# A change to a kernel

A Trainium2 kernel in raw Bass. Each change is traced through the code before it is run; then its result is given, and at the end why.

## The inputs

From the reference program:

~~~python
D_MODEL = 1024
BATCH = 1
SEQ = 256
DEPTH = 2
N_MEM = 256
N_MIXERS = 2
D_MIX = D_MODEL
ML_HEADS = 4
ML_HEAD_DIM = 192
ML_WIDTH = ML_HEADS * ML_HEAD_DIM
ML_CHUNK = 64
RG_WIDTH = 768
RG_BLOCKS = 8
RG_BLOCK_DIM = RG_WIDTH // RG_BLOCKS
RG_CONV = 4
RG_C = 8.0
XA_HEADS = 4
XA_HEAD_DIM = 64
XA_WIDTH = XA_HEADS * XA_HEAD_DIM
PEER_HEADS = 8
PEER_KEYS = 128
PEER_EXPERTS = PEER_KEYS * PEER_KEYS
PEER_HALF = 128
PEER_QDIM = 2 * PEER_HALF
PEER_TOPK = 16
PEER_TOK_BLOCK = 128
DN_ALPHA = (2 * DEPTH) ** 0.25
DN_BETA = (8 * DEPTH) ** -0.25
LN_EPS = 1e-5
N_A = (DEPTH + 1) // 2
N_B = DEPTH // 2
ML_IN = 4 * ML_WIDTH + 2 * ML_HEADS + XA_WIDTH
RG_IN = 2 * RG_WIDTH + XA_WIDTH
N_MIXERS_2 = 4
D_FF = 2816
EPS = 1e-6
S5_GROUP = 16
S5_GROUPS = D_MODEL // S5_GROUP
S5_STATE = 64
DT_MIN = 1e-3
DT_MAX = 1e-1
CONV_W = 31
GM_CHUNK = 128
GM_E = 2 * D_MODEL
GM_HEADS = 8
HEAD_DIM = 64
AT_HEADS = D_MODEL // HEAD_DIM
PATTERNS = ((128, 1), (512, 4), (2048, 16))
BLOCK = 128
def setup_inputs(seed=0):
    out = dict(first_inputs(seed))
    for name, value in second_inputs(seed + 1).items():
        if name != "x":
            out[name + "_2"] = value
    return out
def setup_inputs(seed=0):
    import zlib
    import numpy as np
    out = dict(_drawn_inputs(seed))
    spreads = {}
    factors = {'mlstm_norm_g': 8.0,
     'rglru_conv_b': 5.814,
     'rglru_b_a': 43.955,
     'rglru_b_x': 24.697,
     'peer_w_q': 5.595,
     'peer_subkeys': 5.583,
     'peer_u': 6.181,
     'peer_v': 5.592,
     's5_a_re_2': 200.0,
     's5_b_glu_2': 8.0,
     'cv_b_in_2': 8.0,
     'cv_dw_b_2': 5.117,
     'cv_ln_b_2': 8.0,
     'cv_b_out_2': 6.207,
     's5_a_im_2': 26.712,
     's5_log_dt_2': 28.576,
     's5_b_re_2': 37.168,
     's5_b_im_2': 36.848,
     's5_c_re_2': 37.264,
     's5_c_im_2': 37.32}
    for name, (base, spread) in spreads.items():
        noise = np.random.default_rng([zlib.crc32(name.encode()), seed]).standard_normal(out[name].shape)
        drawn = base * np.exp(spread * noise) if base else spread * noise
        out[name] = __import__('jax').numpy.asarray(drawn.astype(out[name].dtype))
    for name, factor in factors.items():
        out[name] = (out[name] * factor).astype(out[name].dtype)
    return out
~~~

## The kernel

This version passes the check below. Parts that the changes do not touch are left out, as marked.

~~~python
from contextlib import ExitStack
import numpy as np
import concourse.bass as bass
from concourse import mybir
ACT = mybir.ActivationFunctionType
ALU = mybir.AluOpType
AX = mybir.AxisListType.X
F32 = mybir.dt.float32
F32R = mybir.dt.float32r
U32 = mybir.dt.uint32
P = 128
S = 256
TT = S // P
D = 1024
KD = D // P
DEPTH = 2
ALPHA = (2 * DEPTH) ** 0.25
# ... lines 18 to 27 left out
PR_HEADS, PR_K = 8, 16
PR_KEYS = 128
FF = 2816
FF_T = FF // P
S5_J = 32
# ... lines 33 to 36 left out
BANKS = 4
HI_SLOTS = 6
U_SLOTS = V_SLOTS = 8
# ... lines 40 to 42 left out
        self.who, self.found, self.n = who, found, 0
    def step(self, label=None):
        self.n += 1
        if label is not None:
            self.found[label] = (self.who, self.n)
        return 1
def weight_plan(A):
# ... lines 50 to 52 left out
    def rows(name, w, r0, k, p=P):
# ... lines 54 to 65 left out
    def ffn(l, s):
# ... lines 67 to 69 left out
        for c in range(FF_T // 2):
            rows(f"w2.{l}{s}.{c}", A["ffn_w2_2"][l, s // 2], 256 * c, 2)
# ... lines 72 to 84 left out
    plan.append(("r.a", A["rglru_w_a"][0].rearrange("g i j -> i g j"), RG_D, RG_B, RG_D))
    plan.append(("r.i", A["rglru_w_x"][0].rearrange("g i j -> i g j"), RG_D, RG_B, RG_D))
# ... lines 87 to 91 left out
    for l in range(DEPTH):
        ffn(l, 0)
        if l == 0:
# ... lines 95 to 98 left out
            for c in range(4):
                rows(f"s.out{c}", A["s5_w_out_2"][0], 256 * c, 2)
        else:
            for c in range(4):
                columns(f"c.a{c}", A["cv_w_in_2"][0], 256 * c, 256)
                columns(f"c.g{c}", A["cv_w_in_2"][0], D + 256 * c, 256)
            for c in range(4):
                rows(f"c.out{c}", A["cv_w_out_2"][0], 256 * c, 2)
        ffn(l, 2)
    return plan
def slots_of(names, slots, start, fixed=()):
    at, last, fills = start, {}, {}
    place = {}
    for name in names:
        if (name[:3] == "w1." or name in ("s.in0", "c.a0")) and at % 2:
            at += 1
        for first, slot in fixed:
            while name == first and at % slots != slot:
                at += 1
        n = at % slots
        fills[n] = fills.get(n, 0) + 1
        place[name] = (n, fills[n], last.get(n))
        last[n] = name
        at += 1
    return place
def row_plan(A):
    g = [("mnorm", A["mlstm_norm_g"][0])]
    for i in range(DEPTH):
        g += [(f"ln1g{i}", A["ln1_g"][i]), (f"ln1b{i}", A["ln1_b"][i]), (f"ln2g{i}", A["ln2_g"][i]), (f"ln2b{i}", A["ln2_b"][i])]
    for l in range(DEPTH):
# ... lines 129 to 134 left out
COL_PRE, COL_D, COL_GLU, COL_BIN, COL_DWB, COL_LNG, COL_LNB = 0, 48, 56, 64, 80, 88, 96
COL_ROWS = 104
RG_CB, RG_BA, RG_BX, RG_LAM = 32, 40, 48, 56
def build(nc, A, out, known):
    found = {}
# ... lines 140 to 146 left out
    with ctx:
        base = {}
        def sb(name, shape, dt=F32):
            base[name] = -(-nc.sbuf_base // 32) * 32
            return ctx.enter_context(nc.sbuf_tensor(name, shape, dt))
        def over(name, which, at, *shape):
            return nc.alloc_sbuf_tensor_at(name, [P, *shape], F32R, offset=base[which] + 4 * at)
        names = (["pe_steps", "act_steps", "dve_steps", "pool_steps", "params", "tokens", "memory", "stored"]
                 + [f"weights{i}" for i in range(RING)] + [f"rows{i}" for i in range(ROWS)]
                 + [f"u_rows{i}" for i in range(U_SLOTS)] + [f"v_rows{i}" for i in range(V_SLOTS)]
                 + ["s5_b", "s5_c"])
        sems = {n: ctx.enter_context(nc.semaphore(n)) for n in names}
        pe_steps, act_steps, dve_steps, pool_steps, params, tokens, memory, stored, s5_b, s5_c = (
            sems[n] for n in ("pe_steps", "act_steps", "dve_steps", "pool_steps", "params", "tokens", "memory", "stored", "s5_b", "s5_c"))
        def by(label):
            who, n = known[label] if known is not None else ("pe_steps", 1)
            return sems[who], n
        def count_of(label):
            return by(label)[1]
        def landed(name, label):
            n = found.get(("count", name), 0) + 16
# ... lines 168 to 171 left out
        x_tok = sb("x_tok", [P, TT, D])
        x_fm = sb("x_fm", [P, KD, S])
        mix_fm = sb("mix_fm", [P, RG_B + 2, S])
        rowb = sb("rowb", [P, ROWS, D])
        k_mem = sb("k_mem", [P, DEPTH, 2, S])
        v_mem = sb("v_mem", [P, DEPTH, TT, XA_W])
# ... lines 178 to 182 left out
        skT = sb("skT", [P, 2 * DEPTH, PR_KEYS])
        mask32 = sb("mask32", [P, 32])
        iota16 = sb("iota16", [P, PR_K])
        stat = sb("stat", [P, 64])
        arena = sb("arena", [P, ARENA])
        ps = ctx.enter_context(nc.psum_tensor("ps", [P, BANKS, 512], F32))
        acc = ctx.enter_context(nc.psum_tensor("acc", [P, 2 * TT, 512], F32))
        def area(at, *shape):
            n = int(np.prod(shape))
            assert at + n <= ARENA, (at, shape)
            v = arena[:, at:at + n]
            if len(shape) == 2:
                v = v.rearrange("p (a b) -> p a b", b=shape[1])
            elif len(shape) == 3:
                v = v.rearrange("p (a b c) -> p a b c", b=shape[1], c=shape[2])
            elif len(shape) == 4:
                v = v.rearrange("p (a b c d) -> p a b c d", b=shape[1], c=shape[2], d=shape[3])
            return v
        def x_tile(t, k):
            return x_tok[:, t, 128 * k:128 * k + 128]
        block = ctx.enter_context(nc.Block())
        TE = Steps("pe_steps", found)
        AC = Steps("act_steps", found)
        VE = Steps("dve_steps", found)
# ... lines 207 to 209 left out
        tiles, tile_bank = [], {}
        def open_tile(name):
            i = len(tiles)
            if i >= BANKS:
                pe.wait_ge(*by("read " + tiles[i - BANKS]))
# ... lines 215 to 220 stand in the diff
        def chunk(name, e=None):
            _, _, p, k, n = chunks[chunk_at[name]]
            slot, fill, _ = ring_at[name]
            if e is not None:
                engine_of[e.who].wait_ge(sems[f"weights{slot}"], 16 * fill)
            return ring[0:p, slot, 0:k * n].rearrange("p (k n) -> p k n", k=k)
        def mm(o, l, r, first, last):
            return pe.matmul(o, l, r, start=first, stop=last)
# ... lines 229 to 235 left out
        def act_split(name):
            slot, fill, _ = ring_at[name]
            last = hi_at[name][2]
            if last is not None:
                act.wait_ge(pe_steps, count_of("used " + last))
            act.wait_ge(sems[f"weights{slot}"], 16 * fill)
            act.copy(parts(name)[0], flat(name, ring, slot)).then_inc(act_steps, AC.step("hi " + name))
        def dve_split(name):
            slot, fill, _ = ring_at[name]
            hi, lo = parts(name)
            dve.wait_ge(act_steps, count_of("hi " + name))
            dve.wait_ge(sems[f"weights{slot}"], 16 * fill)
            dve.tensor_tensor(lo, flat(name, ring, slot), hi.bitcast(F32), ALU.subtract).then_inc(dve_steps, VE.step("lo " + name))
# ... lines 249 to 258 left out
        def mm3(o, left, right, first, last):
            mm(o, left[0], right[0], first, False)
            mm(o, left[0], right[1], False, False)
            return mm(o, left[1], right[0], False, last)
        def row(name, e):
            i = rows_at[name]
            engine_of[e.who].wait_ge(sems[f"rows{i % ROWS}"], 16 * (i // ROWS + 1))
# ... lines 266 to 288 left out
        def release(name):
            found[f"used {name}"] = (TE.who, TE.n)
# ... lines 291 to 367 left out
        def act_attention_exps(i, p_of, heads):
            for h in heads:
                act.wait_ge(dve_steps, count_of(f"xmax{i}.{h}"))
                o = tile_of(AC, f"xs{i}.{h}")
                for t in range(TT):
                    act.activation(p_of(h)[:, t, :], o[:, 256 * t:256 * t + 256], ACT.Exp,
                                           bias=stat[:, 2 * h + t:2 * h + t + 1], scale=XA_DH ** -0.5,
# ... lines 375 to 381 left out
        def act_attention_out(i, m0):
            for pair in range(2):
                o = tile_of(AC, f"xo{i}.{pair}")
                act.copy(mix_fm[:, m0 + pair, :], o[:, 0:256]).then_inc(act_steps, AC.step(f"read xo{i}.{pair}"))
            found[f"xa{i} ready"] = (AC.who, AC.n)
# ... lines 387 to 392 stand in the diff
            for h in range(2):
                dve.bn_stats(ln_bn[:, t, h, :], x_tok[:, t, 512 * h:512 * h + 512]).then_inc(dve_steps, VE.step())
        def dve_ln_centred(t, g):
            dve.scalar_tensor_tensor(x_tok[:, t, :], x_tok[:, t, :], ln_ag[:, t, 0:1], row(g, VE), ALU.subtract, ALU.mult).then_inc(
                dve_steps, VE.step(f"row {g}"))
        def dve_ln_scaled(t, b, label):
            dve.scalar_tensor_tensor(x_tok[:, t, :], x_tok[:, t, :], ln_std[:, t:t + 1], row(b, VE), ALU.mult, ALU.add).then_inc(
                dve_steps, VE.step(label))
        def dve_mix_ln(i, t):
            g, b = f"ln1g{i}", f"ln1b{i}"
            dve.wait_ge(pe_steps, count_of(f"acc mix{i}.{t}"))
            dve_ln_sum(t)
# ... lines 405 to 414 left out
            dve.wait_ge(dve_steps, VE.n)
            dve_ln_scaled(t, b, f"x xp{i}.{t}")
            dve.wait_ge(dve_steps, VE.n)
            found[f"row {b}"] = (VE.who, VE.n)
# ... lines 419 to 426 stand in the diff
                dve_ln_stats(t)
                dve.wait_ge(dve_steps, VE.n)
                dve.bn_aggr(ln_ag[:, t, :], ln_bn[:, t, :, :].rearrange("p a b -> p (a b)")).then_inc(dve_steps, VE.step())
                dve.wait_ge(dve_steps, VE.n)
# ... lines 431 to 433 left out
            else:
# ... lines 435 to 441 left out
                found[f"x {('xrt', 'ffn00')[i]}.{t}"] = (VE.who, VE.n)
# ... lines 443 to 446 left out
        def x_transposed(name, e, out_of, scale=None, func=None):
            for c in range(KD // 2):
                who = (AC, VE)[c % 2]
                if who is not e:
                    continue
                o = tile_of(e, f"{name}.{c}")
                if scale is None:
                    dst = out_of[:, 2 * c:2 * c + 2, :].rearrange("p a b -> p (a b)")
                    ins = act.copy(dst, o) if e is AC else dve.tensor_copy(dst, o)
                    ins.then_inc(sems[e.who], e.step(f"read {name}.{c}"))
                else:
                    for k in range(2):
                        dst, sc = out_of[:, 2 * c + k, :], scale[:, 2 * c + k:2 * c + k + 1]
                        if e is AC:
                            ins = act.activation(dst, o[:, 256 * k:256 * k + 256], ACT.Copy, scale=sc)
                        else:
                            ins = dve.tensor_scalar(dst, o[:, 256 * k:256 * k + 256], sc, None, ALU.mult)
                        ins.then_inc(sems[e.who], e.step(f"read {name}.{c}"))
# ... lines 465 to 468 left out
        st_k = area(608, 2 * DEPTH, P)
        st_dt = area(1120, 2)
        st_d = area(1122, 32)
        mem_tok, mem_fm = area(2048, TT, D), area(23952, KD, S)
        def sp_inputs():
            nc.sync.dma_start(mem_tok, A["mem"][0].rearrange("(t p) d -> p t d", p=P)).then_inc(memory, landed("memory", "mem loaded"))
        def sp_weights():
            for i, (name, src, p, k, n) in enumerate(chunks):
                if i == 2:
                    nc.sync.dma_start(x_tok[:, :, :], A["x"][0].rearrange("(t p) d -> p t d", p=P)).then_inc(tokens, landed("tokens", "x loaded"))
                    nc.sync.wait_ge(memory, count_of("mem loaded"))
                slot, _, last = ring_at[name]
                if last is not None:
                    nc.sync.wait_ge(pe_steps, count_of("used " + last))
                nc.sync.dma_start(ring[0:p, slot, 0:k * n].rearrange("p (k n) -> p k n", k=k), src).then_inc(sems[f"weights{slot}"], landed(f"weights{slot}", f"chunk {name}"))
# ... lines 484 to 526 left out
        def dve_setup():
# ... lines 528 to 535 left out
            dve.tensor_copy(iota16[:, :], iota_i[:, 0:PR_K]).then_inc(dve_steps, VE.step())
# ... lines 537 to 672 left out
        def act_mlstm():
# ... lines 674 to 677 left out
            act.activation(g_e[0:4, :], g_e[0:4, :], ACT.Exp, scale=-1.0).then_inc(act_steps, AC.step())
# ... lines 679 to 681 left out
            for c in (1, 3, 5):
# ... lines 683 to 685 left out
                if c == 1:
                    act.wait_ge(dve_steps, count_of("guard sum"))
                    act.activation(g_e[0:4, :], g_e[0:4, :], ACT.Exp, scale=-1.0).then_inc(act_steps, AC.step("gates done"))
# ... lines 689 to 719 left out
        def dve_mlstm():
# ... lines 721 to 752 left out
            def value_chunk(c):
                o = tile_of(VE, f"m.{6 + c}").rearrange("p (t n) -> p t n", t=TT)
                at = 256 * c
                while at < 256 * c + 256:
# ... lines 757 to 820 left out
        u_ring, v_ring = area(0, U_SLOTS, D), area(8192, V_SLOTS, D)
        qT = area(20480, 2, 2, S)
        sc = area(16384, TT, 2 * PR_HEADS * PR_KEYS)
        diag = area(23952, PR_K, P)
# ... lines 825 to 827 left out
        sv, si_u, si_f = small(21784, 2, 2, PR_K), small(21848, 2, 2, PR_K), small(21912, 2, 2, PR_K)
        cand, eq = small(21976, 1, PR_K, PR_K)[0], area(22232, 2 * PR_K, PR_K)
        fv, fi = small(22744, 2, PR_K), small(22776, 2, PR_K)
        ab_u, ab_f, ids = area(22808, 2, PR_K), area(22840, 2, PR_K), area(22872, 2, PR_K)
        ix = small(22904, 4, PR_K)
# ... lines 833 to 838 stand in the diff
                    ins = mm(o[:, 256 * (t - ts[0]) + 128 * half:256 * (t - ts[0]) + 128 * half + 128],
                             qT[:, h % 2, half, tokens_of(t)], skT[:, 2 * i + half, :], True, True)
            return ins
        def pe_head_of_tile(i, h, t):
            w = chunk(f"wq{i}.{h}", TE)
# ... lines 844 to 852 left out
        def pe_peer(i):
# ... lines 854 to 868 left out
            for j in range(NJ):
                t = j // PR_HEADS
                if j == PR_HEADS:
                    pe.wait_ge(dve_steps, count_of(f"u used {PR_K * (NJ * i + j) - 1}"))
                for k in range(PR_K):
                    if j == 0 and k == 8:
                        query(2)
                        query_scores(2)
                    if j + 3 < PR_HEADS and k == (4 if j else 10):
                        query(j + 3)
                    if j + 3 < PR_HEADS and k == (10 if j else 14):
                        query_scores(j + 3)
# ... lines 881 to 900 stand in the diff
                act.wait_ge(dve_steps, count_of(f"nmax {i}.{j}"))
                act.activation(ex[b], fv[b], ACT.Exp, bias=nmx[b], accum_out=sm[b]).then_inc(act_steps, AC.step(f"ex {i}.{j}"))
            def read_head_of_tile(h, t):
                o = tile_of(AC, f"pq{i}.{h}.{t}")
                act.copy(qT[:, h, :, tokens_of(t)], o[:, 0:256].rearrange("p (a n) -> p a n", a=2)).then_inc(act_steps, AC.step(f"read pq{i}.{h}.{t}"))
                o = tile_of(AC, f"ps{i}.{h}.{t}")
                act.copy(sc[:, t, 256 * h:256 * h + 256], o[:, 0:256]).then_inc(act_steps, AC.step(f"read ps{i}.{h}.{t}"))
            for t in range(TT):
# ... lines 909 to 915 left out
                act_plain(f"xp{i}", t)
                for h in range(2 - t):
                    read_head_of_tile(h, t)
            def read_head(h):
                o = tile_of(AC, f"pq{i}.{h}")
                act.copy(qT[:, h % 2, :, :].rearrange("p a b -> p (a b)"), o).then_inc(act_steps, AC.step(f"read pq{i}.{h}"))
                o = tile_of(AC, f"ps{i}.{h}")
                act.copy(sc[:, :, 256 * h:256 * h + 256], o.rearrange("p (t n) -> p t n", t=TT)).then_inc(act_steps, AC.step(f"read ps{i}.{h}"))
            for j in range(NJ):
# ... lines 925 to 938 stand in the diff
                    numerators(1)
                if j + 3 < PR_HEADS:
                    read_head(j + 3)
                    if j == 1:
                        read_head_of_tile(1, 1)
                    if j + 3 == PR_HEADS - 1:
# ... lines 945 to 950 stand in the diff
            dve.wait_ge(dve_steps, VE.n)
            dve.max_index(out_i[:, a], out_v[:, a], s).then_inc(dve_steps, VE.step())
            dve.wait_ge(dve_steps, VE.n)
            dve.match_replace(s, out_v[:, a], s, NEG).then_inc(dve_steps, VE.step())
# ... lines 955 to 959 left out
        def dve_select(i, j):
            t, h, b = j // PR_HEADS, j % PR_HEADS, j % 2
            if h < 2:
                dve.wait_ge(act_steps, count_of(f"read ps{i}.{h}.{t}"))
            elif t == 0:
                dve.wait_ge(act_steps, count_of(f"read ps{i}.{h}"))
            for p in range(2):
                dve_topk(sv[b][:, p, :], si_u[b][:, p, :].bitcast(U32), sc[:, t, 256 * h + 128 * p:256 * h + 128 * p + 128])
            dve.tensor_scalar(si_f[b][:, 0, :], si_u[b][:, 0, :].bitcast(U32), float(PR_KEYS * i), None, ALU.add).then_inc(dve_steps, VE.step())
            dve.tensor_copy(si_f[b][:, 1, :], si_u[b][:, 1, :].bitcast(U32)).then_inc(dve_steps, VE.step())
            dve.tensor_tensor(cand, sv[b][:, 0, :].unsqueeze(2).to_broadcast([P, PR_K, PR_K]),
                                     sv[b][:, 1, :].unsqueeze(1).to_broadcast([P, PR_K, PR_K]), ALU.add).then_inc(dve_steps, VE.step())
            dve.wait_ge(dve_steps, VE.n)
            if j >= 2:
                dve.wait_ge(act_steps, count_of(f"ex {i}.{j - 2}"))
            dve_topk(fv[b], fi[b].bitcast(U32), cand.rearrange("p a b -> p (a b)"))
            dve.tensor_scalar(nmx[b], fv[b][:, 0:1], -1.0, None, ALU.mult).then_inc(dve_steps, VE.step(f"nmax {i}.{j}"))
            dve.tensor_scalar(ab_u[:, 0, :].bitcast(U32), fi[b].bitcast(U32), 4, None, ALU.logical_shift_right).then_inc(dve_steps, VE.step())
            dve.tensor_scalar(ab_u[:, 1, :].bitcast(U32), fi[b].bitcast(U32), 15, None, ALU.bitwise_and).then_inc(dve_steps, VE.step())
            dve.wait_ge(dve_steps, VE.n)
            dve.tensor_copy(ab_f, ab_u.bitcast(U32)).then_inc(dve_steps, VE.step())
            dve.wait_ge(dve_steps, VE.n)
            dve.tensor_tensor(eq, ab_f.rearrange("p a b -> p (a b)").unsqueeze(2).to_broadcast([P, 2 * PR_K, PR_K]),
                                     iota16[:, :].unsqueeze(1).to_broadcast([P, 2 * PR_K, PR_K]), ALU.is_equal).then_inc(dve_steps, VE.step())
            dve.wait_ge(dve_steps, VE.n)
            eq4 = eq.rearrange("p (a b) c -> p a b c", a=2)
            dve.tensor_tensor(eq4, eq4, si_f[b].unsqueeze(2).to_broadcast([P, 2, PR_K, PR_K]), ALU.mult).then_inc(dve_steps, VE.step())
            dve.wait_ge(dve_steps, VE.n)
            dve.tensor_reduce(ids.rearrange("p a b -> p (a b)"), eq, AX, ALU.add).then_inc(dve_steps, VE.step())
            dve.wait_ge(dve_steps, VE.n)
            if j >= 4:
                dve.wait_ge(pe_steps, count_of(f"v used {PR_K * (NJ * i + j - 4) + PR_K - 1}"))
            dve.scalar_tensor_tensor(ix[j % 4].bitcast(U32), ids[:, 0, :], float(PR_KEYS), ids[:, 1, :], ALU.mult, ALU.add).then_inc(dve_steps, VE.step(f"ix {i}.{j}"))
            dve.wait_ge(dve_steps, VE.n)
        def x_row(t):
            return (acc[:, 2:4, :] if t == 0 else ps[:, 0:2, :]).rearrange("p a b -> p (a b)")
        def act_x_row(i, t):
# ... lines 997 to 1000 left out
            for half in range(2):
                act.copy(x_row(t)[:, 512 * half:512 * half + 512], x_tok[:, t, 512 * half:512 * half + 512]).then_inc(act_steps, AC.step(f"x row {i}.{t}"))
        def dve_dots(i, j, k0, k1):
            t, b = j // PR_HEADS, j % 2
            if k0 == 0 and j >= 2:
                dve.wait_ge(act_steps, count_of(f"gelu {i}.{j - 2}"))
            if k0 == 0 and j % PR_HEADS == 0:
                dve.wait_ge(act_steps, count_of(f"x row {i}.{t}"))
            for k in range(k0, k1):
                g = PR_K * (NJ * i + j) + k
                dve.wait_ge(sems[f"u_rows{g % U_SLOTS}"], 16 * (g // U_SLOTS + 1))
                r = u_ring[:, g % U_SLOTS, :]
                dve.tensor_tensor_reduce(r, r, x_row(t), 1.0, 0.0, ALU.mult, ALU.add, dots[b][:, k:k + 1]).then_inc(dve_steps, VE.step(f"u used {g}"))
            found[f"dots {i}.{j}{coef_part(j, k1 - 1)[1]}"] = (VE.who, VE.n)
        def dve_coef(i, j, k=0):
            b = j % 2
            picks, part = coef_part(j, k)
            if k == 0:
                dve.wait_ge(act_steps, count_of(f"ex {i}.{j}"))
                dve.reciprocal(sm[b], sm[b]).then_inc(dve_steps, VE.step())
                dve.wait_ge(dve_steps, VE.n)
            dve.wait_ge(act_steps, count_of(f"gelu {i}.{j}{part}"))
            if j >= 2:
                dve.wait_ge(act_steps, count_of(f"diag {i}.{j - 2}.{PR_K - 1}"))
# ... lines 1025 to 1056 stand in the diff
        u_table, v_table = (A[n].rearrange("l e d -> (l e) d") for n in ("peer_u", "peer_v"))
        def pool_peer(i):
            def gather(j, k, ring_, sem_, slots, used, table):
                g = PR_K * (NJ * i + j) + k
                if g >= slots:
                    pool.wait_ge(*by(f"{used} used {g - slots}"))
                pool.indirect_dma_start(ring_[:, g % slots, :], None, table,
                                                  bass.IndirectOffsetOnAxis(ix[j % 4][:, k:k + 1].bitcast(U32), 0),
                                                  element_offset=0).then_inc(sems[f"{sem_}{g % slots}"], landed(f"{sem_}{g % slots}", f"{sem_} {g}"))
            def values(j, k):
# ... lines 1067 to 1070 left out
                at = PR_K * (j - 1) + k
                if j < NJ - 1:
                    return [at]
                if j == NJ - 1:
                    first = PR_K * (j - 1)
# ... lines 1076 to 1079 left out
            for j in range(NJ + 1):
                if j < NJ:
                    pool.wait_ge(dve_steps, count_of(f"ix {i}.{j}"))
                for k in range(PR_K):
                    if j < NJ:
                        gather(j, k, u_ring, "u_rows", U_SLOTS, "u", u_table)
                    for v in values(j, k):
                        gather(v // PR_K, v % PR_K, v_ring, "v_rows", V_SLOTS, "v", v_table)
# ... lines 1088 to 1091 left out
        def pe_rglru():
            for c in range(4):
                w = chunk(f"r.x{c}", TE)
                if c == 0:
                    pe_token_halves("xrt", "r.x0", lambda half: w[:, :, half * RG_D:half * RG_D + RG_D], RG_D)
# ... lines 1097 to 1121 left out
        def act_rglru():
            R = slice(0, RG_D)
            act.wait_ge(dve_steps, count_of("abs lam"))
            act.activation(sp_c[R, 1, :], sp_c[R, 1, :], ACT.Exp, scale=-1.0).then_inc(act_steps, AC.step())
# ... lines 1126 to 1133 left out
            for b in range(RG_B):
                act.activation(a_t[R, b, :], r_g[R, b, :], ACT.Exp, scale=sp_c[R, 2, b:b + 1]).then_inc(act_steps, AC.step())
                act.activation(th[R, b, :], r_g[R, b, :], ACT.Tanh, scale=sp_c[R, 3, b:b + 1]).then_inc(act_steps, AC.step())
# ... lines 1137 to 1139 left out
            act.activation(l1[R, :, :], l1[R, :, :], ACT.Exp, scale=-0.5).then_inc(act_steps, AC.step())
            act.wait_ge(act_steps, AC.n)
            act.activation(th[R, :, :], th[R, :, :], ACT.Sqrt, scale=2.0).then_inc(act_steps, AC.step("sqrt parts"))
# ... lines 1143 to 1191 left out
        hn = area(0, TT, D)
# ... lines 1193 to 1203 left out
        def acc_rows(t):
            return acc[:, 2 * t:2 * t + 2, :].rearrange("p a b -> p (a b)")
        def acc_half(t, half):
            return acc[:, 2 * t + half, :]
        def act_post(n, src, t, gain, ready, junk):
# ... lines 1209 to 1217 left out
            act.activation(psq[:, t:t + 1], psq[:, t:t + 1], ACT.Sqrt, scale=1.0 / (D * gain ** 2), bias=eps_of(gain)).then_inc(
                act_steps, AC.step(f"pstd {n}.{t}"))
        def dve_post(n, src, t, tmp, ready, last):
# ... lines 1221 to 1234 left out
            dve.scalar_tensor_tensor(x_tok[:, t, :], tmp[:, t, :], psq[:, t:t + 1], x_tok[:, t, :], ALU.mult, ALU.add).then_inc(
# ... lines 1236 to 1238 left out
        def act_square_mean(n, t, junk):
            act.wait_ge(dve_steps, count_of(f"x {n}.{t}"))
            act.wait_ge(act_steps, AC.n)
            act.activation(junk, x_tok[:, t, :], ACT.Square, accum_out=ssq[:, t:t + 1]).then_inc(act_steps, AC.step())
            act.wait_ge(act_steps, AC.n)
            act.wait_ge(dve_steps, count_of("eps"))
            act.activation(ssq[:, t:t + 1], ssq[:, t:t + 1], ACT.Sqrt, scale=1.0 / D, bias=eps_of(1.0)).then_inc(act_steps, AC.step(f"std {n}.{t}"))
# ... lines 1246 to 1265 left out
        def act_halves(n, t):
            for half in range(2):
                o = tile_of(AC, f"{n}t.{t}.{half}")
                for q in range(4):
                    m = 4 * half + q
                    act.activation(x_hi[:, m, tokens_of(t)], o[:, P * q:P * q + P], ACT.Copy, scale=pre_scale(n)[:, m:m + 1]).then_inc(
                        act_steps, AC.step(f"x hi {n}.{t}.{half}"))
# ... lines 1273 to 1281 left out
        def dve_normed(n, t):
            dve_root(n, t)
            dve.tensor_scalar(hn[:, t, :], x_tok[:, t, :], ssq[:, t:t + 1], None, ALU.mult).then_inc(dve_steps, VE.step(f"hn {n}.{t}"))
        def act_feature_half(n, t):
            o = tile_of(AC, f"{n}t.{t}.0")
            for q in range(4):
                act.activation(x_fm[:, q, tokens_of(t)], o[:, P * q:P * q + P], ACT.Copy, scale=pre_scale(n)[:, q:q + 1]).then_inc(
                    act_steps, AC.step(f"read {n}t.{t}.0"))
        def act_plain(n, t):
            for half in range(2):
                o = tile_of(AC, f"{n}t.{t}.{half}")
                act.copy(x_fm[:, 4 * half:4 * half + 4, tokens_of(t)], o.rearrange("p (k n) -> p k n", k=4)).then_inc(
                    act_steps, AC.step(f"read {n}t.{t}.{half}"))
# ... lines 1295 to 1341 left out
        junk_f = area(2048, D)
        UNITS = [(c, t) for c in range(FF_T // 2) for t in range(TT)]
        def ffn_chunks(l, s):
            up = [f"{w}.{l}{s}.{c}" for c in range(FF_T // 2) for w in ("w1", "w3")]
            return up + [f"w2.{l}{s}.{c}" for c in range(FF_T // 2)]
        def pe_ffn(l, s, before, nxt, tail):
# ... lines 1348 to 1383 left out
            for c in range(whole):
                down(c, range(TT)).then_inc(pe_steps, TE.step(f"used w2.{l}{s}.{c}"))
# ... lines 1386 to 1391 left out
            for c in range(whole, FF_T // 2):
# ... lines 1393 to 1395 left out
                if c < FF_T // 2 - 1:
                    ins.then_inc(pe_steps, TE.step(f"used w2.{l}{s}.{c}"))
# ... lines 1398 to 1401 left out
        def act_ffn(l, s, nxt, after=()):
            n = f"ffn{l}{s}"
            names = ffn_chunks(l, s)
# ... lines 1405 to 1409 left out
            for i, (c, t) in enumerate(UNITS):
                if i < 2:
                    act_split(names[4 + i])
                elif i > 2:
                    act_split(names[3 + i])
# ... lines 1415 to 1419 left out
                act.activation(sg[:, i % 4, :], o[:, 0:256], ACT.Silu, scale=ssq[:, t:t + 1]).then_inc(act_steps, AC.step(f"silu {n}.{i}"))
# ... lines 1421 to 1424 left out
            for name in names[3 + len(UNITS):] + list(after):
                act_split(name)
            act_boundary(n, nxt, acc_half, 0.5, acc_ready(n), junk_f)
        def dve_ffn(l, s, nxt, after=()):
            n = f"ffn{l}{s}"
            names = ffn_chunks(l, s)
# ... lines 1431 to 1437 left out
            for i, (c, t) in enumerate(UNITS):
                if i < 2:
                    dve_split(names[4 + i])
                elif i > 2:
                    dve_split(names[3 + i])
# ... lines 1443 to 1453 left out
            for name in names[3 + len(UNITS):] + list(after):
                dve_split(name)
            dve_boundary(n, nxt, acc_half, tmp_f, acc_ready(n))
        def pe_out(n, names, lhs, nxt, ready, ready_second=None, lhs_split=None):
            n_all = sum(chunks[chunk_at[c]][3] for c in names)
            for t in range(TT):
# ... lines 1460 to 1462 left out
                for name in names:
# ... lines 1464 to 1477 left out
                    if t and name != names[-1]:
                        ins.then_inc(pe_steps, TE.step(f"used {name}"))
# ... lines 1480 to 1493 left out
        S5_G = S5_J // 4
# ... lines 1495 to 1502 left out
        bbz = area(14336, 2, 2, 4, P)
        bbk = area(16384, S5_L, 2, S5_J, 16)
        cpu = area(20480, S5_L + 1, 2, S5_J, 16)
        b_raw = area(9216, 2, S5_J, 16)
# ... lines 1507 to 1513 stand in the diff
        y_fm = x_fm
        y_lo = (k_mem[:, :, :, :].rearrange("p a b c -> p (a b c)").rearrange("p (j c) -> p j c", c=S5_C),
                v_mem[:, :, :, :].rearrange("p a b c -> p (a b c)").rearrange("p (j c) -> p j c", c=S5_C))
        d_eye = v_mem[:, :, :, :].rearrange("p a b c -> p (a b c)").rearrange("p (j o) -> p j o", o=32)
        TWO_PI = 6.2831850
        Y_ACT = (2, 1)
        def s5v(k):
            if k < 16:
                return skT[:, :, :].rearrange("p a b -> p (a b)")[:, S5_J * k:S5_J * k + S5_J]
            return mix_fm[:, KD + (k - 16) // 8, S5_J * (k % 8):S5_J * (k % 8) + S5_J]
# ... lines 1524 to 1537 left out
        def pe_s5():
# ... lines 1539 to 1590 left out
            pe.wait_ge(dve_steps, count_of("acc ffn00 read"))
# ... lines 1592 to 1609 left out
            for c in range(4):
                if c:
                    glu.append(open_tile(f"s.g{c}"))
# ... lines 1613 to 1619 left out
        def u4_rows(e, c):
            o = tile_of(e, f"s.u{c}")
            for m in range(S5_L):
                for q in range(4):
# ... lines 1624 to 1626 left out
                    ins.then_inc(sems[e.who], e.step(f"read s.u{c}"))
# ... lines 1628 to 1656 left out
        def act_s5_whole(g):
            act.wait_ge(pool_steps, count_of(f"ang {g}"))
            act.activation(whole, ang, ACT.Copy, bias=ROUND).then_inc(act_steps, AC.step())
            act.wait_ge(act_steps, AC.n)
            act.activation(whole, whole, ACT.Copy, bias=-ROUND).then_inc(act_steps, AC.step(f"whole {g}"))
        def act_s5_cs(g):
# ... lines 1663 to 1666 left out
            act.activation(cs[:, b, 1, :, :], ang, ACT.Sin, scale=TWO_PI / 2).then_inc(act_steps, AC.step())
# ... lines 1668 to 1670 left out
            act.activation(cs[:, b, 0, :, :], cs[:, b, 1, :, :], ACT.Copy, scale=-2.0, bias=1.0).then_inc(act_steps, AC.step())
            act.wait_ge(act_steps, AC.n)
            act.activation(cs[:, b, 1, :, :], ang, ACT.Sin, scale=TWO_PI).then_inc(act_steps, AC.step(f"cs {g}"))
        def act_s5():
# ... lines 1675 to 1680 left out
            act.activation(s5v(V_SIN), s5v(V_ANG), ACT.Sin, scale=TWO_PI).then_inc(act_steps, AC.step())
            act.activation(s5v(V_COS), s5v(V_ANG), ACT.Sin, scale=TWO_PI / 2).then_inc(act_steps, AC.step("sines"))
            act_s5_whole(0)
            act_s5_cs(0)
            for part in range(2):
# ... lines 1686 to 1690 left out
                for m in range(0, KD, 4):
                    o = tile_of(AC, f"s.c{part}{m}").rearrange("p (j two h) -> p two j h", two=2, h=16)
                    for two in range(2):
                        r = slice(64 * two, 64 * two + 64)
                        act.activation(cpu[r, 0, part, 4 * m:4 * m + 16, :], o[r, two, :, :], ACT.Copy,
                                       scale=-1.0 if part else 1.0).then_inc(act_steps, AC.step(f"read s.c{part}{m}"))
# ... lines 1697 to 1762 left out
        def pool_s5():
            pool.wait_ge(pe_steps, count_of("acc ffn00.1"))
# ... lines 1765 to 1801 left out
        def c_power(eng, E, k, t1, t2):
            states = near_states if E is VE else of_states
            eng.tensor_tensor(t1, cpu[:, 0, :, :, :], states(V_AR[k]), ALU.mult).then_inc(sems[E.who], E.step())
            eng.tensor_tensor(t2, cpu[:, 0, :, :, :], states(V_AI[k]), ALU.mult).then_inc(sems[E.who], E.step())
            eng.wait_ge(sems[E.who], E.n)
            eng.tensor_tensor(cpu[:, k, 0, :, :], t1[:, 0, :, :], t2[:, 1, :, :], ALU.add).then_inc(sems[E.who], E.step())
            eng.tensor_tensor(cpu[:, k, 1, :, :], t1[:, 1, :, :], t2[:, 0, :, :], ALU.subtract).then_inc(sems[E.who], E.step())
            eng.wait_ge(sems[E.who], E.n)
# ... lines 1810 to 1816 left out
        def dve_s5_params():
# ... lines 1818 to 1886 left out
            dve.wait_ge(dve_steps, count_of("acc ffn00 read"))
# ... lines 1888 to 2013 left out
        def act_products(n_f, f, k0, k1):
            act.wait_ge(dve_steps, count_of(f"read c.{f}"))
            for k in range(k0, k1):
                i = CV_TAPS * n_f + k
                if i >= 8:
                    act.wait_ge(pool_steps, count_of(f"product used {i - 8}"))
                act.activation(c_prod[:, i % 8, :], z_pad[:, f, k:k + S], ACT.Copy, scale=tap_of(f, k)).then_inc(act_steps, AC.step(f"product {i}"))
        def pool_conv():
            for n_f, (f, taps_here) in enumerate(POOL_WORK):
                at = CV_TAPS * n_f
                for k in range(2):
# ... lines 2025 to 2029 left out
                    else:
                        pool.tensor_copy(to, c_prod[:, (at + k) % 8, :]).then_inc(pool_steps, PO.step(f"product used {at + k}"))
                for k in range(2, taps_here):
# ... lines 2033 to 2035 left out
                    pool.tensor_tensor(to, to, c_prod[:, (at + k) % 8, :], ALU.add).then_inc(pool_steps, PO.step(f"product used {at + k}"))
# ... lines 2037 to 2040 left out
        def act_conv():
            n = "mid11"
            act.wait_ge(pe_steps, count_of("acc ffn10.1"))
            for k in range(15):
                act.activation(c_diag[:, k, :], ident[:, :], ACT.Copy, scale=tap_of(PE_TAP, k)).then_inc(act_steps, AC.step(f"tap {k}"))
# ... lines 2046 to 2054 left out
            for k in range(15, CV_TAPS):
                act_products(len(POOL_TAPS), SHARED, min(k - 15, POOL_SHARE), min(k - 14, POOL_SHARE))
                act.wait_ge(pe_steps, count_of(f"tap used {k - 15}"))
                act.activation(c_diag[:, k % 15, :], ident[:, :], ACT.Copy, scale=tap_of(PE_TAP, k)).then_inc(act_steps, AC.step(f"tap {k}"))
            act_products(len(POOL_TAPS), SHARED, CV_TAPS - 15, POOL_SHARE)
            act.wait_ge(pe_steps, count_of(f"tap used {CV_TAPS - 1}"))
# ... lines 2061 to 2072 left out
            for t in range(TT):
                for k in range(KD):
                    act.wait_ge(dve_steps, count_of(f"normed c{t}.{k // 4}"))
                    act.activation(c_tile(t)[:, k, :], c_tile(t)[:, k, :], ACT.Silu, bias=col[:, COL_LNB + k:COL_LNB + k + 1],
                                   scale=col[:, COL_LNG + k:COL_LNG + k + 1]).then_inc(act_steps, AC.step(f"c silu {t}.{k}"))
            for name in ffn_chunks(1, 2)[:2]:
                act_split(name)
            act_boundary(n, "ffn12", out_half, 1.0, lambda t: f"c out {t}", c_sq[:, 0:4, :].rearrange("p a b -> p (a b)"))
        def dve_conv():
            n = "mid11"
            dve.memset(z_pad[:, :, 0:CP], 0.0).then_inc(dve_steps, VE.step())
            dve.memset(ones_d, 1.0 / D).then_inc(dve_steps, VE.step())
# ... lines 2085 to 2089 left out
            def taps(f, k0, k1):
                for k in range(k0, k1):
# ... lines 2092 to 2147 left out
            for name in ffn_chunks(1, 2)[:2]:
                dve_split(name)
            def out_rows(t):
                dve.wait_ge(pe_steps, count_of(f"acc {n}.{t}"))
                dve.tensor_tensor(tmp_c[:, t, :], acc_rows(t), row("cvbout", VE), ALU.add).then_inc(dve_steps, VE.step(f"c out {t}"))
                dve.wait_ge(dve_steps, VE.n)
                found["row cvbout"] = (VE.who, VE.n)
            dve_boundary(n, "ffn12", out_half, area(0, TT, D), lambda t: f"c out {t}", out_rows)
        def out_half(t, half):
            return tmp_c[:, t, 512 * half:512 * half + 512]
        def pool_rows(a, b):
            plan = row_plan(A)
            for i in range(a, b):
# ... lines 2161 to 2164 left out
                pool.dma_start(rowb[:, i % ROWS, 0:w], src.partition_broadcast(P)).then_inc(sems[f"rows{i % ROWS}"], landed(f"rows{i % ROWS}", f"row loaded {name}"))
        @block.tensor
        def _(_):
# ... lines 2168 to 2175 left out
            for i in range(DEPTH):
# ... lines 2177 to 2186 left out
        def _(_):
# ... lines 2188 to 2192 left out
            for i in range(DEPTH):
                if i == 0:
                    act_mlstm()
                else:
                    act_plain("xrt", 1)
# ... lines 2198 to 2210 stand in the diff
                act_split(name)
            act_halves("ffn00", 1)
            act_square_mean("ffn00", 1, junk_f)
            act_ffn(0, 0, "mid01")
            act_s5()
            act_ffn(0, 2, "ffn10", ffn_chunks(1, 0)[:2])
# ... lines 2217 to 2220 left out
        def _(_):
# ... lines 2222 to 2224 left out
            for i in range(DEPTH):
# ... lines 2226 to 2230 left out
            dve_halves("ffn00", 1)
            for name in ffn_chunks(0, 0)[2:4]:
                dve_split(name)
            dve_root("ffn00", 1)
            dve_ffn(0, 0, "mid01")
            dve_s5()
            dve_ffn(0, 2, "ffn10", ffn_chunks(1, 0)[:2])
# ... lines 2238 to 2255 left out
        def _(sync):
            sp_inputs()
            sp_weights()
            for t in range(TT):
                sync.wait_ge(dve_steps, count_of(f"x end.{t}"))
                sync.dma_start(out[0, P * t:P * t + P, :], x_tok[:, t, :]).then_inc(stored, landed("stored", "stored"))
# ... lines 2262 to 2269 left out
def kernel(**inputs):
    import concourse.bacc as bacc
    from concourse.bass_utils import run_bass_kernel_spmd
    def program(known):
        nc = bacc.Bacc("TRN2", target_bir_lowering=False, num_devices=1)
        A = {n: nc.dram_tensor(f"in_{n}", inputs[n].shape, F32, kind="ExternalInput").ap() for n in _INS}
        out = nc.dram_tensor("out", (1, S, D), F32, kind="ExternalOutput").ap()
# ... lines 2277 to 2282 left out
~~~

## The check

Each version is built for the chip and then run in the instruction-level simulator with its race detector on. The run must end, and the outputs must be finite and agree with the reference within bounds. A version can fail by a data race, a semaphore race, a deadlock, NaN or inf, wrong values, a read of memory that it has not written, or a refusal by the build. The simulator fills memory that was never written with NaN and refuses most reads of bytes that still belong to an earlier tile.

## Change 1, to the kernel above

~~~diff
--- before.py
+++ after.py
@@ -215,6 +215,11 @@
             tiles.append(name)
             tile_bank[name] = i % BANKS
             return ps[:, i % BANKS, :]
+        def past_token_rows(i):
+            while len(tiles) % BANKS != 2:
+                name = f"token rows {i}.{len(tiles) % BANKS}"
+                tile_bank[name] = len(tiles) % BANKS
+                tiles.append(name)
         def tile_of(e, name):
             engine_of[e.who].wait_ge(pe_steps, count_of("tile " + name))
             return ps[:, tile_bank[name], :]
@@ -387,6 +392,8 @@
         x_hi, x_lo = over("x_hi", "x_fm", 0, KD, S), over("x_lo", "mix_fm", 0, KD, S)
         ln_bn, ln_ag, ln_std = (stat[:, 0:24].rearrange("p (t a b) -> p t a b", t=2, a=2),
                                 stat[:, 24:28].rearrange("p (t b) -> p t b", t=2), stat[:, 28:30])
+        def dve_ln_joined(t):
+            dve.tensor_tensor(x_tok[:, t, :], x_tok[:, t, :], acc_rows(t), ALU.add).then_inc(dve_steps, VE.step())
         def dve_ln_sum(t):
             dve.scalar_tensor_tensor(x_tok[:, t, :], x_tok[:, t, :], ALPHA, acc_rows(t), ALU.mult, ALU.add).then_inc(dve_steps, VE.step())
         def dve_ln_stats(t):
@@ -419,8 +426,11 @@
         def dve_peer_ln(i, t, part):
             g, b = f"ln2g{i}", f"ln2b{i}"
             if part == 0:
-                dve.wait_ge(pe_steps, count_of(f"v used {PR_K * (NJ * i + PR_HEADS * (t + 1)) - 1}"))
-                dve_ln_sum(t)
+                dve.wait_ge(pe_steps, count_of(f"v summed {i}.{t}"))
+                if t:
+                    dve_ln_joined(t)
+                else:
+                    dve_ln_sum(t)
                 dve.wait_ge(dve_steps, VE.n)
                 found[f"acc peer{i} read"] = (VE.who, VE.n)
             elif part == 1:
@@ -833,6 +843,15 @@
         ex, dots, gel, coef = small(22968, 2, PR_K), small(23000, 2, PR_K), small(23032, 2, PR_K), small(23064, 2, PR_K)
         nmx, sm = small(23096, 2, 1), small(23098, 2, 1)
         NJ = TT * PR_HEADS
+        DVE_ROWS = {NJ - 2: (3, 6, 9, 12, 15), NJ - 1: (2, 5, 9, 11, 13, 15)}
+        LAST_ROWS = ((PR_HEADS - 1, PR_K - 1), (NJ - 1, max(k for k in range(PR_K) if k not in DVE_ROWS[NJ - 1])))
+        T0_AT = 4
+        def on_dve(j, k):
+            return k in DVE_ROWS.get(j, ())
+        def last_diag(j, k):
+            while on_dve(j, k):
+                j -= 1
+            return j
         def scores(i, o, h, ts):
             for t in ts:
                 for half in range(2):
@@ -881,20 +900,32 @@
                     if j == 1 and k == 12:
                         pe_head_of_tile(i, 1, 1)
                         release(f"wq{i}.1")
-                    if j == NJ - 1 and k == 10:
+                    if j == NJ - 1 and k == T0_AT:
+                        past_token_rows(i)
                         pe_tokens(("xrt", "ffn00")[i], 0)
+                    if on_dve(j, k):
+                        continue
                     g = PR_K * (NJ * i + j) + k
                     pe.wait_ge(act_steps, count_of(f"diag {i}.{j}.{k}"))
                     pe.wait_ge(sems[f"v_rows{g % V_SLOTS}"], 16 * (g // V_SLOTS + 1))
                     for half in range(2):
                         ins = mm(acc[:, 2 * t + half, :], diag[:, k, :], v_ring[:, g % V_SLOTS, 512 * half:512 * half + 512],
-                                 j % PR_HEADS == 0 and k == 0, j % PR_HEADS == PR_HEADS - 1 and k == PR_K - 1)
+                                 j % PR_HEADS == 0 and k == 0, (j, k) in LAST_ROWS)
                     ins.then_inc(pe_steps, TE.step(f"v used {g}"))
+                    found[f"v summed {i}.{t}"] = (TE.who, TE.n)
             found[f"acc peer{i}"] = (TE.who, TE.n)
         def coef_part(j, k):
             if 0 < j < NJ - 1:
                 return slice(0, PR_K), ""
             return (slice(0, 8), " first") if k < 8 else (slice(8, PR_K), "")
+        def act_first_tile(i):
+            if i == 0:
+                act_plain("xrt", 0)
+            else:
+                act_halves("ffn00", 0)
+                for name in ffn_chunks(0, 0)[:2]:
+                    act_split(name)
+                act_square_mean("ffn00", 0, sc[:, 0, 0:D])
         def act_peer(i):
             def numerators(j):
                 b = j % 2
@@ -925,14 +956,18 @@
                 b = j % 2
                 for k in range(PR_K):
                     picks, part = coef_part(j, k)
+                    if j == NJ - 1 and k == 8:
+                        act_first_tile(i)
                     if k == picks.start:
                         act.wait_ge(dve_steps, count_of(f"dots {i}.{j}{part}"))
                         act.activation(gel[b][:, picks], dots[b][:, picks], ACT.Gelu).then_inc(act_steps, AC.step(f"gelu {i}.{j}{part}"))
                         act.wait_ge(dve_steps, count_of(f"coef {i}.{j}{part}"))
                         if j == PR_HEADS + 2:
                             act_sqrt(f"peer{i}.0", ln_std[:, 0:1])
+                    if on_dve(j, k):
+                        continue
                     if j:
-                        act.wait_ge(pe_steps, count_of(f"v used {PR_K * (NJ * i + j - 1) + k}"))
+                        act.wait_ge(pe_steps, count_of(f"v used {PR_K * (NJ * i + last_diag(j - 1, k)) + k}"))
                     act.activation(diag[:, k, :], ident[:, :], ACT.Copy, scale=coef[b][:, k:k + 1]).then_inc(act_steps, AC.step(f"diag {i}.{j}.{k}"))
                 if j == 0:
                     read_head(2)
@@ -945,6 +980,8 @@
                         act_x_row(i, 1)
                 if j + 2 < NJ:
                     numerators(j + 2)
+                if j == NJ - 4:
+                    act.activation(x_tok[:, 1, :], x_tok[:, 1, :], ACT.Copy, scale=ALPHA).then_inc(act_steps, AC.step(f"x scaled {i}"))
         def dve_topk(out_v, out_i, s):
             a, b = slice(0, 8), slice(8, 16)
             dve.max(out_v[:, a], s).then_inc(dve_steps, VE.step())
@@ -1025,32 +1062,66 @@
             dve.scalar_tensor_tensor(coef[b][:, picks], ex[b][:, picks], sm[b], gel[b][:, picks], ALU.mult, ALU.mult).then_inc(
                 dve_steps, VE.step(f"coef {i}.{j}{part}"))
             dve.wait_ge(dve_steps, VE.n)
+        def dve_value_rows(i, j, k0, k1):
+            for k in range(k0, k1):
+                if not on_dve(j, k):
+                    continue
+                g = PR_K * (NJ * i + j) + k
+                dve.wait_ge(act_steps, count_of(f"x scaled {i}"))
+                dve.wait_ge(sems[f"v_rows{g % V_SLOTS}"], 16 * (g // V_SLOTS + 1))
+                dve.scalar_tensor_tensor(x_tok[:, 1, :], v_ring[:, g % V_SLOTS, :], coef[j % 2][:, k:k + 1], x_tok[:, 1, :],
+                                         ALU.mult, ALU.add).then_inc(dve_steps, VE.step(f"v used {g}"))
+                dve.wait_ge(dve_steps, VE.n)
         def dve_peer(i):
             dve_select(i, 0)
             dve_mix_ln(i, 1)
-            for j in range(NJ):
-                if j == NJ - 1:
-                    dve_coef(i, j - 1)
+            for j in range(NJ - 1):
                 dve_dots(i, j, 0, 2)
-                if 0 < j < NJ - 1:
+                if j:
                     dve_coef(i, j - 1, 8 if j == 1 else 0)
                 dve_dots(i, j, 2, 4)
                 if PR_HEADS + 2 <= j < PR_HEADS + 5:
                     dve_peer_ln(i, 0, (0, 2, 3)[j - PR_HEADS - 2])
                 dve_dots(i, j, 4, 8)
-                if j in (0, NJ - 1):
+                if j == 0:
                     dve_dots(i, j, 8, 10)
                     dve_coef(i, j)
-                if j + 1 < NJ:
-                    dve_select(i, j + 1)
+                dve_select(i, j + 1)
                 if j == PR_HEADS + 2:
                     dve_peer_ln(i, 0, 1)
-                dve_dots(i, j, 10 if j in (0, NJ - 1) else 8, PR_K)
-            dve_coef(i, NJ - 1, 8)
+                dve_dots(i, j, 10 if j == 0 else 8, PR_K)
+            last = NJ - 1
+            dve_coef(i, last - 1)
+            dve_dots(i, last, 0, 5)
+            dve_value_rows(i, last - 1, 0, 4)
+            dve_dots(i, last, 5, 7)
+            dve_value_rows(i, last - 1, 4, 7)
+            dve_dots(i, last, 7, 8)
+            dve_value_rows(i, last - 1, 7, 10)
+            dve_dots(i, last, 8, 9)
+            dve_value_rows(i, last - 1, 10, 13)
+            dve_dots(i, last, 9, 10)
+            dve_coef(i, last)
+            dve_value_rows(i, last - 1, 13, PR_K)
+            dve_dots(i, last, 10, 11)
             if i == DEPTH - 1:
                 dve_halves("ffn00", 0)
-                for name in ffn_chunks(0, 0)[:2]:
-                    dve_split(name)
+            dve_dots(i, last, 11, 12)
+            dve_value_rows(i, last, 0, 3)
+            dve_dots(i, last, 12, 13)
+            if i == DEPTH - 1:
+                dve_split(ffn_chunks(0, 0)[0])
+            dve_dots(i, last, 13, 14)
+            dve_value_rows(i, last, 3, 6)
+            dve_dots(i, last, 14, 15)
+            if i == DEPTH - 1:
+                dve_split(ffn_chunks(0, 0)[1])
+            dve_dots(i, last, 15, PR_K)
+            for bank in range(BANKS):
+                found[f"read token rows {i}.{bank}"] = (VE.who, VE.n)
+            dve_coef(i, last, 8)
+            dve_value_rows(i, last, 8, PR_K)
+            if i == DEPTH - 1:
                 dve_root("ffn00", 0)
             for part in range(4):
                 dve_peer_ln(i, 1, part)
@@ -1507,7 +1578,7 @@
         c_raw = area(10240, 2, KD, P)
         d_tmp1 = acc[:, 1:3, :].rearrange("p a (j h) -> p a j h", h=16)
         d_tmp2 = area(1024, 2, S5_J, 16)
-        p_tmp1, p_tmp2 = area(4096, 2, S5_J, 16), area(5120, 2, S5_J, 16)
+        p_tmp1, p_tmp2 = area(12288, 2, S5_J, 16), area(13312, 2, S5_J, 16)
         sgm = area(2048, KD, S)
         z_hi, z_lo = over("z_hi", "arena", 0, KD, S), over("z_lo", "arena", 6144, KD, S)
         u4 = mix_fm[:, 0:KD, :].rearrange("p a (b c) -> p (a b) c", c=S5_C)
@@ -2198,13 +2269,6 @@
                     act_rglru()
                 act_sqrt(f"mix{i}.0", ln_std[:, 0:1])
                 act_peer(i)
-                if i == 0:
-                    act_plain("xrt", 0)
-                else:
-                    act_square_mean("ffn00", 0, junk_f)
-                    act_halves("ffn00", 0)
-                    for name in ffn_chunks(0, 0)[:2]:
-                        act_split(name)
                 act_sqrt(f"peer{i}.1", ln_std[:, 1:2])
             act.wait_ge(pe_steps, count_of("acc peer1"))
             for name in ffn_chunks(0, 0)[2:4]:
~~~

### Trace

1. Hunks in order.
 - `past_token_rows` appends dummy names until the next `ps` bank is 2.
 - `dve_ln_joined` adds `acc_rows(t)` to `x_tok`.
 - `dve_peer_ln` waits on `v summed` and joins for t=1.
 - `DVE_ROWS`, `LAST_ROWS`, `T0_AT`, `on_dve`, `last_diag`: rows of j=14 and 15 move off PE.
 - `pe_peer`: tokens at k=4, rows skipped, new stop flag.
 - `act_first_tile` runs inside j=15; the diag wait goes through `last_diag`; ACT scales `x_tok[:,1]` at j=12.
 - `dve_value_rows` and a hand-written last trip for DVE.
 - `p_tmp1/2` move from arena 4096..6144 to 12288..14336.
 - The old first-tile block after `act_peer` is removed.

2. Arithmetic of t=1. ACT writes ALPHA*x once. DVE then performs `v*coef + x` for five rows of j=14 and six of j=15. PE sums the other 117 of 128 rows into acc banks 2 and 3. `dve_ln_joined` adds them, so the total is ALPHA*x plus all 128 rows. For t=0 the old `dve_ln_sum` stays. The join has one PSUM input, which is legal, and `coef[...][:, k:k+1]` is a [P,1] scalar in SBUF.

3. Accumulation flags. j=8, k=0 starts banks 2 and 3; k=0 of j=8 is not a DVE row. The last PE row of j=15 is the largest k outside (2,5,9,11,13,15), which is 14. (7,15) closes t=0. `v summed {i}.{t}` is overwritten on each step, so its final value is j=7,k=15 for t=0 and j=15,k=14 for t=1. The first DVE read of each sum waits for exactly that count.

4. Does ACT's scaling race with other uses of `x_tok[:,1]`? Its last readers are the xp transposes and the `act_x_row` copy. ACT has already consumed the xp tiles and made the x row by j=4. DVE rows wait on `x scaled`. Each DVE row then ends with `dve.wait_ge(dve_steps, VE.n)`, so consecutive in-place sums are ordered.

5. Diag reuse. For j=15,k=3, `on_dve(14,3)` gives 13, the last PE reader of diag[3]. For k=0 it gives 14. `dve_coef` waits on `diag j-2 .15`: for j=15 that is 13.15, and 13 has no DVE rows, so the label exists. coef 14 sits in buffer 0 and coef 15 in buffer 1, so the late rows of 14 are not overwritten.

6. Semaphore of reused v slots. The gather waits through `*by(f"{used} used {g - slots}")`, which returns the sem of whichever engine registered the label, so DVE-used slots wait on `dve_steps`. The `dve_select` wait that names `pe_steps` goes up to j-4 = 11, all PE rows.

7. Can the last trip deadlock? The body of `values` for j=15 is partly left out. Two natural mappings are tried.
 - Two v rows per u row: u15.5 follows v14.8 and v14.9, needing PE's 14.0 and 14.1. u15.6 follows v14.11, needing 14.3, which DVE finishes before `dve_dots(i, last, 5, 7)`. u15.8 follows v14.14, needing 14.6, which was done before dots 7. u15.9 follows v15.1, needing 14.9, done before dots 8. u15.11 needs 14.12, done before dots 9. u15.12 needs 14.15, done before dots 10. u15.14 needs 15.2, done before dots 12. u15.15 needs 15.5, done before dots 14.
 - One per u row: u15.15 needs only u used 15.7, and row 14.15 is asked for after dots 9.
 Both advance.

8. ACT and DVE in the last trip. `dots 15 first` is set last by the call ending at 8. ACT's first gelu needs that; DVE's `dve_coef(i, last)` comes after dots 9. ACT makes diags 15.0 to 15.7 and enters `act_first_tile`. PE reaches k=4 with diags 0,1,3, and opens the token tiles without needing diags 8 on. For i=1 DVE's `dve_halves` then has its PE and ACT producers ahead of it, and none of them needs dots 11..15. The two splits on ACT precede the second gelu, and DVE's splits need only those.

9. Token banks. x row 1 occupies `ps` banks 0 and 1 and is still being read at k=4. With the skip, t=0 token tiles open in 2 and 3, so no bank is shared with DVE's dots. The next use of 0 or 1 waits on `read token rows`, recorded after dots 15. If the count was already 2 mod 4, no dummy is added, but PE opens its next tile only after it has waited for diags 15.8 on, whose coefficients DVE makes after the dots.

10. What if the count was 3 mod 4? Dummy names would take banks 3, 0, 1, and the second token tile would wait on `read token rows i.3`, after dots 15, while DVE at i=1 waits in `dve_halves` before dots 11. That would hang. At i=1 the peer phase itself opens 4 xp tiles, 8 per-tile and 12 whole-head tiles, 24 in all, 0 mod 4. Layer 0's alignment leaves 2, then tokens add 4 over two tiles, leaving 2 again. Attention opens 10. The tile count of `pe_rglru` is left out, so the residue is not established; no printed line shows 3.

11. Memory of the early first tile. `junk_f` (2048..3072) lies in the u ring, still read now, and has been replaced by `sc[:, 0, 0:D]`, 16384..17408. Its last reader is DVE's selection of j=7, and ACT waits for `x ffn00.0`, which is issued after it. `x_hi` lies on `x_fm`, last read by queries before the token tile on PE. Split buffers are in left-out lines; whether they lie in u-ring bytes cannot be seen.

12. `p_tmp1/2`: 1024 floats each, 12288..13312 and 13312..14336. `c_raw` ends at 12288 and `bbz` starts at 14336, so neither overlaps. Lines 1495 to 1502, where `cs`, `ang` and `whole` are placed, are left out. The v ring's late DVE readers lie before `acc ffn00.1`, which Pool awaits.

13. Removed block. Its work moved wholesale into `act_first_tile`; `act_sqrt(peer{i}.1)` still follows. `dve_root("ffn00", 0)` comes after the last value rows, when ACT's std is already made.

14. Weighing. No printed line yields a fault. The riskiest new access is PE's early token tile beside DVE's reads of x row 1, closed by `while len(tiles) % BANKS != 2` with the recorded `read token rows`. Remaining risk is the unseen bank residue (hang) and unseen placements (race). The forecast is a pass.

Verdict before the run: it passes the check (chance of passing: 70 in 100).

### Result

The version passed the check. It also gave the right result on a Trainium2 chip.

## Why change 1 passed

A near version failed with a data race:

~~~text
PsumBankConflict: PSUM bank conflict (core 0): PE WRITE(ps) and the earlier DVE READ(ps) both use PSUM bank 0, partitions 0-31, and nothing orders them: the earlier instruction is DVE instruction #1106 and engine PE is only synchronized with DVE instructions through #1102.
[cut]
~~~

From that version to this one:

~~~diff
--- before.py
+++ after.py
@@ -216,4 +216,9 @@
             tile_bank[name] = i % BANKS
             return ps[:, i % BANKS, :]
+        def past_token_rows(i):
+            while len(tiles) % BANKS != 2:
+                name = f"token rows {i}.{len(tiles) % BANKS}"
+                tile_bank[name] = len(tiles) % BANKS
+                tiles.append(name)
         def tile_of(e, name):
             engine_of[e.who].wait_ge(pe_steps, count_of("tile " + name))
@@ -897,4 +902,5 @@
                         release(f"wq{i}.1")
                     if j == NJ - 1 and k == T0_AT:
+                        past_token_rows(i)
                         pe_tokens(("xrt", "ffn00")[i], 0)
                     if on_dve(j, k):
@@ -920,5 +926,5 @@
                 for name in ffn_chunks(0, 0)[:2]:
                     act_split(name)
-                act_square_mean("ffn00", 0, junk_f)
+                act_square_mean("ffn00", 0, sc[:, 0, 0:D])
         def act_peer(i):
             def numerators(j):
@@ -1112,4 +1118,6 @@
                 dve_split(ffn_chunks(0, 0)[1])
             dve_dots(i, last, 15, PR_K)
+            for bank in range(BANKS):
+                found[f"read token rows {i}.{bank}"] = (VE.who, VE.n)
             dve_coef(i, last, 8)
             dve_value_rows(i, last, 8, PR_K)
@@ -1571,5 +1579,5 @@
         d_tmp1 = acc[:, 1:3, :].rearrange("p a (j h) -> p a j h", h=16)
         d_tmp2 = area(1024, 2, S5_J, 16)
-        p_tmp1, p_tmp2 = area(4096, 2, S5_J, 16), area(5120, 2, S5_J, 16)
+        p_tmp1, p_tmp2 = area(12288, 2, S5_J, 16), area(13312, 2, S5_J, 16)
         sgm = area(2048, KD, S)
         z_hi, z_lo = over("z_hi", "arena", 0, KD, S), over("z_lo", "arena", 6144, KD, S)
~~~

`x_row(1)` is `ps[:, 0:2, :]`, so the dot products of the second token half read PSUM banks 0 and 1, which are also in the tile rotation.

Before the change, the first token tiles opened at `k == 10` of the last trip. PE had by then waited for diags 15.8 and 15.9, whose coefficients DVE makes after all dots of that trip. Change 1 opens them at `T0_AT = 4`, where PE has needed only the first coefficients, while DVE still has dots to run.

`open_tile` waits only for `"read " + tiles[i - BANKS]`, the reader of an earlier registered tile. The x row is not a registered tile, so that wait does not cover it. The near version's message, which names engines and a bank but no source lines, fits this: a PE write and an earlier DVE read (likely a `dve_dots`) both in bank 0, with PE synchronized only through #1102 and the read at #1106.

`while len(tiles) % BANKS != 2` makes the two token tiles land in banks 2 and 3. The dummy names stand for the skipped banks, and `found[f"read token rows {i}.{bank}"]`, recorded after the last dots, makes a later tile that reuses a dummy's bank wait for those reads.

The rule is stated by the message; the Trainium skill's PSUM page agrees that two engines may not be in one bank and quadrant together.

The trace in hindsight. The decisive step was 9, and 14 named the right access and line.

False: step 11, "Its last reader is DVE's selection of j=7". `sc[:, 0, 0:D]` holds heads 0 to 3, so the last reader is the selection of j=3; the wait on `x ffn00.0` still covers it. Step 7, "needs only u used 15.7": in that one-for-one order Pool also waits for v used 14.6 before v14.14; DVE finishes that row before dots 7. Step 8, "ACT makes diags 15.0 to 15.7": 15.2 and 15.5 are skipped. Step 9, "The next use of 0 or 1 waits on `read token rows`", is too broad: with a count of 1 mod 4, bank 0 gets no dummy, and its next use is ordered by PE's earlier wait for diags 15.8 on, whose coefficients DVE makes after the dots.

Step 7 guessed the hidden body of `values`; the tile count in 10 and the placements in 11 and 12 rested on left-out lines. The run settles that no hang or reported race arises there; it does not print the count.

To carry over. When PE work that opens rotating PSUM tiles is moved earlier, check whether any bank in the rotation holds data outside the tile list, and which wait had kept PE behind its last reader.
